# A change to a kernel

A Trainium2 kernel in raw Bass. Each change is traced through the code before it is run; then its result is given, and at the end why.

## The inputs

From the reference program:

~~~python
D_MODEL = 1024
BATCH = 1
SEQ = 256
DEPTH = 1
CHUNK = 64
Q_BLOCK = 128
EPS = 1e-6
FOX_HEADS = 4
FOX_DIM = 128
GDN_HEADS = 4
GDN_DK = 128
GDN_DV = 128
GDN_CONV = 4
SB_HEADS = 4
SB_DIM = 128
MEM_TOKENS = 256
MEM_HEADS = 4
MEM_DIM = 128
D_FF = 2816
FFN_CONV = 3
N_BRANCH = 3
FOX_W = FOX_HEADS * FOX_DIM
GDN_KW = GDN_HEADS * GDN_DK
GDN_VW = GDN_HEADS * GDN_DV
SB_W = SB_HEADS * SB_DIM
MEM_W = MEM_HEADS * MEM_DIM
IN_SPLITS = (
    FOX_W, FOX_W, FOX_W, FOX_HEADS,
    GDN_KW, GDN_KW, GDN_VW, GDN_HEADS, GDN_HEADS, GDN_VW,
    SB_W, SB_W, SB_W,
    N_BRANCH * D_MODEL,
)
N_IN = sum(IN_SPLITS)
D_MIX = D_MODEL
N_ATTN_HEADS = 8
ATTN_HEAD_DIM = 64
D_ATTN = N_ATTN_HEADS * ATTN_HEAD_DIM
D_POOL = D_MIX - D_ATTN
POOL_WINDOWS = (2, 4, 8, 16)
N_POOL_GROUPS = len(POOL_WINDOWS)
POOL_GROUP_DIM = D_POOL // N_POOL_GROUPS
D_IN = 3 * D_ATTN + D_POOL
MOBA_BLOCK = 256
MOBA_TOPK = 3
Q_CHUNK = 32
N_MEM = 256
XA_HEADS = 4
XA_HEAD_DIM = D_MODEL // XA_HEADS
def setup_inputs(seed=0):
    out = dict(first_inputs(seed))
    for name, value in second_inputs(seed + 1).items():
        if name != "x":
            out[name + "_2"] = value
    return out
def setup_inputs(seed=0):
    import zlib
    import numpy as np
    out = dict(_drawn_inputs(seed))
    spreads = {}
    factors = {'norm_mix': 3.277,
     'fox_qnorm': 8.0,
     'fox_knorm': 8.0,
     'gdn_onorm': 6.936,
     'gate_bias': 8.0,
     'norm_xq': 8.0,
     'norm_mem': 8.0,
     'mq_norm': 8.0,
     'mk_norm': 8.0,
     'norm_ffn': 12.602,
     'ffn_conv_b': 24.774,
     'ffn1_pre_g_2': 64.0,
     'ffn1_post_g_2': 64.0,
     'mix_pre_g_2': 48.081,
     'pool_scale_2': 56.432,
     'mix_post_g_2': 54.945,
     'xa_pre_g_2': 8.0,
     'mem_g_2': 6.633,
     'xa_post_g_2': 63.22,
     'ffn2_pre_g_2': 64.0,
     'ffn2_post_g_2': 64.0}
    for name, (base, spread) in spreads.items():
        noise = np.random.default_rng([zlib.crc32(name.encode()), seed]).standard_normal(out[name].shape)
        drawn = base * np.exp(spread * noise) if base else spread * noise
        out[name] = __import__('jax').numpy.asarray(drawn.astype(out[name].dtype))
    for name, factor in factors.items():
        out[name] = (out[name] * factor).astype(out[name].dtype)
    return out
~~~

## The kernel

This version passes the check below. Parts that the changes do not touch are left out, as marked.

~~~python
from contextlib import ExitStack
import numpy as np
import concourse.bass as bass
from concourse import mybir
F32 = mybir.dt.float32
F32R = mybir.dt.float32r
ALU = mybir.AluOpType
ACT = mybir.ActivationFunctionType
AX_X = mybir.AxisListType.X
P = 128
T = 256
NT = T // P
D = 1024
KD = D // P
HD = 128
NH = 4
# ... lines 17 to 25 left out
AHEAD = ('fox', 'mem', 'xa', 'moba')
# ... lines 27 to 38 left out
def param_columns():
    col, n = {}, 0
    for name, rows in [("norm_mix", 8), ("norm_xq", 8), ("norm_mem", 8), ("norm_ffn", 8), ("ffn1_pre_g_2", 8),
                       ("mix_pre_g_2", 8), ("xa_pre_g_2", 8), ("mem_g_2", 8), ("ffn2_pre_g_2", 8),
                       ("gdn_conv", 48), ("fox_qnorm", 1), ("fox_knorm", 1), ("gdn_onorm", 1),
                       ("mq_norm", 1), ("mk_norm", 1)]:
# ... lines 45 to 52 left out
ROUGH = {"lo": 2.29, "hi": 1.92, "add": 1.23, "copy": 1.2, "cv_mul": 0.9, "cv_add": 2.2, "cv_silu": 0.63, "gated": 1.35,
         "ns": 1.06, "nr": 0.42, "nd": 0.66, "nh": 0.95, "nl": 0.48, "resid": 1.22, "gsig": 4.6, "gzs": 4.0, "tables": 1.5,
         "hn_sum": 0.86, "hn_sq": 0.63, "hn_r": 1.3, "hn_mul": 0.75,
# ... lines 56 to 60 left out
         ("sc", "fox"): 1.3, ("sm", "fox"): 1.25, ("ex", "fox"): 0.9, ("pn", "fox"): 0.85, ("pt", "fox"): 0.67,
         ("pc", "fox"): 0.5, ("pv", "fox"): 0.65, ("oc", "fox"): 0.35,
         ("sc", "moba"): 0.65, ("sm", "moba"): 1.5, ("ex", "moba"): 0.95, ("pn", "moba"): 0.85, ("pt", "moba"): 0.67,
         ("pc", "moba"): 0.5, ("pv", "moba"): 0.65, ("oc", "moba"): 0.3, ("ol", "moba"): 0.44,
         ("sc", "mem"): 0.86, ("sm", "mem"): 0.9, ("ex", "mem"): 1.1, ("pn", "mem"): 0.95, ("pt", "mem"): 0.88,
         ("pc", "mem"): 0.6, ("pv", "mem"): 0.86, ("oc", "mem"): 0.35, ("ol", "mem"): 0.44,
         ("sc", "xa"): 1.7, ("sm", "xa"): 0.9, ("ex", "xa"): 1.1, ("pn", "xa"): 0.95, ("pt", "xa"): 0.88,
# ... lines 68 to 72 left out
class Plan:
    def __init__(self):
        self.steps, self.number, self.engine = [], {}, {}
        self.count = {"pe": 0, "act": 0, "dve": 0, "pool": 0}
        self.clock, self.ended = {"pe": 0.0, "act": 0.0, "dve": 0.0, "pool": 0.0}, {}
        self.norm_base, self.chunks, self.bank_read, self.bank_wait, self.ready, self.fresh = {}, [], {}, {}, {}, {}
        self.quartered = set()
    def add(self, engine, name, *args, behind=0.0):
        if name == "lo":
            behind = self.ended["hi", args[0]]
        elif name == "hi" and ("mm", args[0] - RING, 1) in self.ended:
            behind = max(self.ended["mm", args[0] - RING, 1], self.ended["lo", args[0] - RING] + 5.8)
        elif engine == "pe" and name in ("mm", "mma"):
            behind = self.ended["lo", args[0]]
        elif name in ("add", "copy", "cv_mul", "gated", "rows0", "resid"):
            behind = max(end_ for key_, end_ in self.ended.items() if key_[0] == "mm")
        elif name in BEHIND:
            behind = max(behind, self.ended.get((BEHIND[name], *args), 0.0))
        if name == "ns" and args[0] == "mem_g_2":
            behind = self.ended["nd", "norm_mem", 1] + 11.0
        if name == "nl":
            behind = max(end_ for key_, end_ in self.ended.items() if key_[0] == "nh")
        cost = ROUGH.get(name, ROUGH.get((name, *args[:1]), 0.3))
        if name in ("mm", "mma"):
            cost = {"S": 0.8, "A": 2.88, "O": 2.88, "W": 2.82, "V": 2.74, "R": 2.74}[self.chunks[args[0]]["kind"]]
            if name == "mma" or ("mma", *args) in self.ended:
                cost /= 2
        self.clock[engine] = max(self.clock[engine], behind) + cost
        self.ended[(name, *args)] = self.clock[engine] + 0.12
        self.count[engine] += 1
        self.steps.append((engine, name, args))
        self.number[(name, *args)] = self.count[engine]
        self.engine[name] = engine
    def take(self, user, banks, reader):
        self.bank_wait[user] = [r for r in dict.fromkeys(self.bank_read.get(b) for b in banks) if r]
        for b in banks:
            self.bank_read[b] = reader
def build_chunks(w):
# ... lines 111 to 113 left out
    def cols(name, c0, x, banks, evac, **k):
        out.append(dict(kind="A", srcs=[((0, 256), kpn(w[name][:, c0:c0 + 256]))], x=x, banks=banks, evac=evac, **k))
# ... lines 116 to 119 left out
    def wide(name, c0, x, evac, banks=None, **k):
        out.append(dict(kind="W", srcs=[((0, 256), kpn(w[name][:, c0:c0 + 256]))], x=x, banks=banks or two_banks(), evac=evac, **k))
    def vals(name, c0, x, evac, banks=None, halves=(0, 1), **k):
        banks = banks or two_banks()
        for half in halves:
            out.append(dict(kind="V", half=half, srcs=[((0, 512), kpn(w[name][512 * half:512 * half + 512, c0:c0 + 512]))],
                            x=x, banks=banks, evac=evac if half else None, **k))
    def rows(name, n, x, evac, base, order=None):
        for nth, j in enumerate(order or range(n)):
            out.append(dict(kind="R", j=j, first=nth == 0, last=nth == n - 1,
# ... lines 130 to 134 left out
    out.append(dict(kind="S", srcs=[((0, 8), kpn(w[win][:, GB:GB + 8])), ((8, 12), kpn(w[win][:, FF:FF + 4])),
                                    ((12, P), kpn(w[win][:, GZ:GZ + P - 12]))], x="x", banks=(2,), evac="rows"))
    for what, c0 in (("fq", FQ), ("fk", FK)):
        for i in range(2):
            wide(win, c0 + 256 * i, "x", "add", to=what, i=i)
    vals(win, FV, "x", "vcopy", to="fv")
    for what, c0 in (("sq", SQ), ("sk", SK)):
        for i in range(2):
            wide(win, c0 + 256 * i, "x", "add", to=what, i=i)
    vals(win, SV, "x", "vcopy", to="sv")
    for i in range(2):
        wide(win, GZ + 256 * i, "x", "add", to="gz", i=i)
    for i in range(12):
        wide(win, GATES + 256 * i, "x", "add", to="gate", i=i)
    for br in BRANCHES:
        name = ("w_oa", "w_ob", "w_oc")[br]
        for i in range(2):
            out.append(dict(kind="O", srcs=[((0, 512), kpn(w[name][:, 512 * i:512 * i + 512]))], x="y%d" % br, br=br,
                            i=i, banks=(2 * i, 2 * i + 1), evac="gated"))
    rows("w_out", 4, "x", "resid", 4)
    for i in range(2):
        wide("w_mkv", 256 * i, "m1", "add", ((2, 3), (0, 1))[i], to="mk", i=i)
    for i in range(2):
        wide("w_mq", 256 * i, "x", "add", ((2, 3), (0, 1))[i], to="mq", i=i)
    vals("w_mkv", 512, "m1", "vcopy", (6, 7), to="mv")
    def xa_k(i, banks=None):
        wide("xa_wkv_2", 256 * i, "m2", "add", banks, to="xk", i=i)
    def xa_v(i, banks=None):
        vals("xa_wkv_2", 1024 + 512 * i, "m2", "vcopy", banks, to="xv%d" % i)
# ... lines 164 to 178 left out
        rows(down, KF // 2, "h%d" % f, evac, base)
    ffn(0, "w_up", "w_up", "w_down", DFF, "resid", 4)
    xa_k(3, (2, 3))
    ffn(1, "ffn1_w_gate_2", "ffn1_w_up_2", "ffn1_w_down_2", 0, "post", 4)
    xa_v(0, (2, 3))
    win = "w_in_2"
    turn[0] = 0
    for i in range(2):
        wide(win, 1536 + 256 * i, "x", "add", to="pin", i=i)
    for i in (0, 2):
        wide(win, 256 * i, "x", "add", to="qk", i=i)
    vals(win, 1024, "x", "vcopy", to="bv")
    for i in (1, 3):
        wide(win, 256 * i, "x", "add", to="qk", i=i)
    rows("w_out_2", 4, "y5", "post", (2, 3, 0, 1), (2, 3, 0, 1))
    xa_v(1, (4, 5))
    for i in range(4):
        wide("xa_wq_2", 256 * i, "x", "add", ((6, 7), (0, 1), (2, 3), (0, 1))[i], to="xq", i=i)
    rows("xa_wo_2", 4, "y5", "post", 0)
    for ch in out[-2:]:
        ch["by_token"] = True
    first = len(out)
    ffn(2, "ffn2_w_gate_2", "ffn2_w_up_2", "ffn2_w_down_2", 0, "post", 4)
    out[first]["by_token"] = True
    for c in out:
        c.setdefault("name", "")
        c.setdefault("by_token", False)
    return out
def build_plan(chunks):
    pl = Plan()
    pl.chunks = chunks
    n = len(chunks)
    side, late = [], []
    ready = {f"y{br}": [("yl", br)] for br in range(3)}
    for j in range(2):
        ready["ym", j] = [("ol", "mem", 2 * j), ("ol", "mem", 2 * j + 1)]
    finished, long_ = {}, []
    def input_of(step):
# ... lines 217 to 222 stand in the diff
                 "sc": {"moba": ("qk", 2 + args[1] // 4), "xa": ("xq", args[1])}.get(args[0]) if name == "sc" else None,
                 "pv": ({"moba": "bv", "fox": "fv", "mem": "mv", "xa": "xv1"}[args[0]], None) if name == "pv" else None,
                 "z_s": ("sk", 1), "z_o": ("sv", None)}.get(name) or (None, None)
        for c, ch in enumerate(chunks):
            if to and ch.get("to") == to and ch.get("i") == i and ch["evac"]:
                return pl.ended.get(("copy" if i is None else "add", c), 1e9)
        return 0.0
    def fits(chain):
        link_ = chain[0]
        ready_ = finished.get(id(chain), 0.0)
        for s in link_:
            if not callable(s):
                ready_ = max(ready_, input_of(s))
        first_ = "pe" if callable(link_[0]) else link_[0][0]
        if first_ != "pe":
            return ready_ <= max(pl.clock["pe"], pl.clock[first_]) + EARLY
        return ready_ <= pl.clock["pe"] + (EARLY if chain is not long_ else EARLY_LONG)
    def hook(force=False):
        chosen = [chain for chain in side if chain and (force or fits(chain))]
        links = [chain.pop(0) for chain in chosen]
        for i in range(max((len(link_) for link_ in links), default=0)):
            for chain, link_ in zip(chosen, links):
                if i < len(link_):
                    finished[id(chain)] = place(link_[i], finished.get(id(chain), 0.0))
        side[:] = [chain for chain in side if chain]
    def place(s, behind=0.0):
        if callable(s):
            s()
            return max(pl.clock.values())
        pl.add(*s, behind=max(behind, min(input_of(s), 1e8)))
        return behind if s[0] == "pool" else pl.ended[tuple(s[1:])]
    def drain():
        while side:
            hook(True)
    def split(c):
        if c < n:
            pl.add("act", "hi", c)
            pl.add("dve", "lo", c)
    def mm(c, early=True, mid=(), keep=False):
        ch = chunks[c]
# ... lines 263 to 272 left out
        while any(step not in pl.number for step in pl.ready[c]) and side:
# ... lines 274 to 277 left out
        end = {"conv": ("cv_add", c), "vcopy": ("copy", c), "add": ("add", c),
# ... lines 279 to 285 left out
        elif ch["kind"] == "V" and ch["half"] == 0:
            pl.take(("mm", c, 0), ch["banks"], ("copy", c + 1))
        elif ch["kind"] == "R" and ch["first"]:
            e = c
            while not chunks[e]["last"]:
                e += 1
            for t in range(NT):
                pl.take(("mm", c, t), ch["banks"][2 * t:2 * t + 2], end[chunks[e]["evac"]][:1] + (e, t))
# ... lines 294 to 311 left out
        for s in mid:
            place(s)
# ... lines 314 to 320 left out
        elif ev == "conv":
            pl.add("act", "cv_mul", c)
            pl.add("dve", "cv_add", c)
            late.append(("act", "cv_silu", c))
        elif ev == "vcopy" and not keep:
            pl.add("act", "copy", c)
        elif ev == "add" and not keep:
            pl.add("dve", "add", c)
        elif ev == "gate":
            pl.add("dve", "ga", ch["f"], ch["i"])
            late.append(("act", "fs", ch["f"], ch["i"]))
# ... lines 332 to 356 left out
    def quarter(c, part):
        if side or halved(c):
# ... lines 359 to 361 left out
    def norm_after(c):
        return {"w_out": "norm_xq", "w_mo": "norm_ffn", "w_down": "ffn1_pre_g_2", "ffn1_w_down_2": "mix_pre_g_2",
                "w_out_2": "xa_pre_g_2", "xa_wo_2": "ffn2_pre_g_2", "ffn2_w_down_2": None}[chunks[c]["name"]]
    def halved(c):
        return chunks[c]["name"] in ("xa_wo_2", "ffn2_w_down_2") and chunks[c]["last"]
# ... lines 367 to 391 left out
    def seam(c, name, base):
        last_, gate_ = c + 1, c + 2
        pl.ready[c], pl.ready[last_] = ready["y5", chunks[c]["j"]], ready["y5", chunks[last_]["j"]]
        pl.ready[gate_], pl.fresh[gate_], ready["x"] = [], ("nl2", name), None
        pl.norm_base[name] = base
# ... lines 397 to 441 left out
        pl.take(("mm", gate_, 0), chunks[gate_]["banks"], ("ga", chunks[gate_]["f"], chunks[gate_]["i"]))
# ... lines 443 to 449 left out
        pl.add("dve", "ga", chunks[gate_]["f"], chunks[gate_]["i"])
        late.append(("act", "fs", chunks[gate_]["f"], chunks[gate_]["i"]))
    def fill_and_turn(c, name, base):
# ... lines 453 to 456 left out
        if chunks[c]["evac"] == "vcopy":
            pl.add("act", "copy", c)
        else:
            pl.add("dve", "add", c)
    def norm_turn(name, base, into="x"):
        pl.norm_base[name] = base
        for j, ks in enumerate(turns(name)):
# ... lines 464 to 469 left out
    def hn(*jobs):
        links = [[("act", "hn_sq", jobs[0])]]
        for n, job in enumerate(jobs):
            links.append([("pe", "hn_sum", job), ("act", "hn_r", job), ("dve", "hn_mul", job)]
                         + [("act", "hn_sq", after) for after in jobs[n + 1:n + 2]])
        return links
# ... lines 476 to 489 left out
    def heads_of(kind, heads):
        links = [[("pe", "sc", kind, heads[0]), ("dve", "sm", kind, heads[0]), ("act", "ex", kind, heads[0])],
                 [("dve", "pn", kind, heads[0])]]
        for h, nxt in zip(heads, heads[1:] + [None]):
            turn_ = [("pe", "pt", kind, h), ("act", "pc", kind, h)]
            out_ = [("pe", "pv", kind, h), ("act", "oc", kind, h)] + ([("dve", "ol", kind, h)] if kind != "fox" else [])
            if nxt is not None:
                turn_ = [turn_[0], ("pe", "sc", kind, nxt), turn_[1], ("dve", "sm", kind, nxt), ("act", "ex", kind, nxt)]
                out_.insert(1, ("dve", "pn", kind, nxt))
            links += [turn_, out_]
        return links
# ... lines 501 to 517 left out
    side.append([[("pe", "rows0p"), ("dve", "rows1")],
# ... lines 519 to 521 left out
    a += hn("gq0", "gk0", "gq1", "gk1")
    for t in range(2):
        a += gdn(t)
    a += hn("go0", "go1")
    side.append(a)
# ... lines 527 to 529 left out
    b += hn("fq0", "fq1", "fk0", "fk1")
    side.append(b)
# ... lines 532 to 534 left out
    b += heads_of("fox", list(range(NH)))
    if not any(chain is b for chain in side):
        side.append(b)
# ... lines 538 to 544 left out
    if not any(chain is b for chain in side):
        side.append(b)
# ... lines 547 to 553 left out
    drain()
    def blend(*qs):
        for q in qs:
            pl.add("dve", "mix", q)
            pl.add("act", "mixh", q)
            pl.add("dve", "mixl", q)
    for nth, br in enumerate(BRANCHES):
        pl.add("act", "gsig", br)
        mm(c)
        if nth == 0:
            pl.add("act", "yh", BRANCHES[2])
            pl.add("dve", "yl", BRANCHES[2])
        if nth == 2:
            pl.add("act", "tables", "blend")
            blend(0, 1)
        mm(c + 1)
        if nth == 0:
            pl.add("pool", "mem_load")
        if nth == 1:
            pl.add("dve", "premix")
        c += 2
    split(c + LEAD)
    blend(2, 3)
    norm_scale("norm_mem")
    ready["x"] = ("mixl",)
    mm(c, early=False)
    mm(c + 1)
    turn_m1 = [[lambda: norm_turn("norm_mem", 0, "m1")]]
    side.append(turn_m1)
    finished[id(turn_m1)] = pl.ended["nd", "norm_mem", 1]
    mm(c + 2)
    mm(c + 3)
    c += 4
    mm(c)
    fill_and_turn(c + 1, "norm_xq", 4)
    c += 2
    side.append(hn("mk0", "mk1"))
    pl.add("pool", "mem2_load")
    mm(c)
    norm_scale("mem_g_2")
# ... lines 594 to 609 stand in the diff
    mm(c)
    drain()
    mm(c + 1)
    c += 2
    fill_and_turn(c, "norm_ffn", 0)
    c += 1
    pl.add("pool", "gain_load", 0)
    for _ in range(KF + KF // 2):
        mm(c)
        c += 1
    fill_and_turn(c, "ffn1_pre_g_2", 4)
    c += 1
    for _ in range(KF + KF // 2):
        mm(c)
        c += 1
    pl.add("pool", "gain_load", 1)
    mm(c)
    fill_and_turn(c + 1, "mix_pre_g_2", 4)
    c += 2
    pl.add("pool", "pool_tables")
    mm(c)
    pl.add("dve", "pl_cnt")
    mm(c + 1)
    for g in range(4):
        pl.add("pool", "pl_win", g)
    mm(c + 2)
    mm(c + 3)
    c += 4
    for lane in range(2):
        side.append(heads_of("moba", [lane, lane + 2]) + heads_of("moba", [lane + 4, lane + 6]))
    mm(c)
    mm(c + 1)
    pl.take(("pl_mm",), (0, 1), ("pl_l",))
    mm(c + 2, mid=[("pe", "pl_mm"), ("act", "pl_h"), ("dve", "pl_l")])
    mm(c + 3)
    c += 4
    for j in range(2):
        ready["y5", j] = [("ol", "moba", 4 * j + 2), ("ol", "moba", 4 * j + 3)]
# ... lines 648 to 651 left out
    drain()
# ... lines 653 to 658 left out
    for i in range(4):
        mm(c)
        c += 1
        if i < 2:
            side.append(heads_of("xa", [i, i + 2]))
    for j in range(4):
        ready["y5", j] = [("ol", "xa", j)]
    while any(("ol", "xa", 1) == s[1:] for chain in side for link_ in chain for s in link_):
# ... lines 667 to 669 left out
    drain()
# ... lines 671 to 678 left out
def two_blocks_kernel(nc, w, out):
    chunks = build_chunks(w)
    plan = build_plan(chunks)
    COL, n_first, n_cols = param_columns()
    with ExitStack() as fixed:
        def sb(name, shape, dt=F32, stack=fixed):
            return stack.enter_context(nc.sbuf_tensor(name, shape, dt))
# ... lines 686 to 688 left out
        x = sb("x_tok", [P, NT, D])
# ... lines 690 to 747 left out
        xs = sb("xs", [P, NT, D], stack=r2p)
        gain = sb("gain", [P, D], stack=r2p)
# ... lines 750 to 752 left out
        xv_ = sb("xv_", [P, NT, D], stack=r2p)
        r2 = ExitStack()
        mk_ = sb("mk_", [P, NH, T], stack=r2)
        memx = sb("memx", [P, NT, D], stack=r2)
# ... lines 757 to 759 left out
        mq_ = sb("mq_", [P, NH, T], stack=r2)
        S2 = [sb(f"S2{i}", [P, 512], stack=r2) for i in range(2)]
        PT2 = [sb(f"PT2{i}", [P, 512], stack=r2) for i in range(2)]
# ... lines 763 to 785 left out
        def half_of(h):
            return slice(0, D) if h is None else slice(512 * h, 512 * h + 512)
        def row_banks(c, t):
            b = chunks[c]["banks"][2 * t]
# ... lines 790 to 805 left out
        pe_done, act_done, dve_done, pool_done = (sem(s) for s in ("pe_done", "act_done", "dve_done", "pool_done"))
# ... lines 807 to 811 left out
        def at(name, *args):
            return plan.number[(name, *args)]
        landed, used = [], [0] * RING
        for c, ch in enumerate(chunks):
            used[c % RING] += 16 * len(ch["srcs"])
            landed.append(used[c % RING])
        LOG_EXP = "natural_log_exp_and_others"
        last = {ch["name"]: c for c, ch in enumerate(chunks) if ch["kind"] == "R"}
# ... lines 820 to 824 left out
        POSTS = [c for c, ch in enumerate(chunks) if ch["evac"] == "post"]
        def width(ch):
            return {"A": 256, "W": 256, "S": 256, "V": 512, "O": 512, "R": 1024}[ch["kind"]]
        def chunk_of(to, i):
            return max(c for c, ch in enumerate(chunks)
                       if (ch.get("to") == to or ch["evac"] == to) and (i is None or ch.get("i") == i))
        def pair(f, i):
            cg, cu = (c for c, ch in enumerate(chunks) if ch.get("f") == f and ch.get("i") == i)
            return cg, cu
        def run(e, engine, steps):
            n = 0
            for eng, name, args in plan.steps:
                if eng != engine:
                    continue
                if n and engine != "pe" and name not in ("hi", "lo", "nl", "nl2"):
                    e.wait_ge(DONE[engine], n)
                steps[name](*args)
                n += 1
        def gate_row(i):
            return gates[0:4, i, :]
        W2, E2, GBR, EBR = gates[0:4, 0:2, :], gates[0:4, 2:4, :], gate_row(4), gate_row(5)
        SP2, BETA, GLOG, TAIL, ETAIL, EGC, BEGC = gates[0:4, 6:8, :], *(gate_row(i) for i in range(8, 14))
        R12 = gates[0:12, 14, :]
        prow = gates[:, 0:3, 0:P]
        lev_tmp = [gates[:, 15, i * P:(i + 1) * P] for i in range(2)]
        xs1 = gates[:, 16:24, :].rearrange("p a b -> p (a b)").rearrange("p (t d) -> p t d", t=NT)
        BOTH = {"x": xhl, "m1": mhl, "m2": m2hl}
        XHL = {"x": (xh, xl), "m1": (mh, ml), "m2": (m2h, m2l), "ym": (y2h, y2l), "y5": (y5h, y5l),
               "h0": (hh, hl), "h1": (hh, hl), "h2": (hh, hl)}
        for br in range(3):
            XHL[f"y{br}"] = (ybh[br], ybl[br])
        NORM = {"norm_mix": (x, xh, xl), "norm_xq": (x, xh, xl), "norm_ffn": (x, xh, xl), "norm_mem": (memx, mh, ml),
                "ffn1_pre_g_2": (x, xh, xl), "mix_pre_g_2": (x, xh, xl), "xa_pre_g_2": (x, xh, xl),
                "ffn2_pre_g_2": (x, xh, xl), "mem_g_2": (memx, m2h, m2l)}
        TO = {"fq": fq_, "fk": fk_, "sq": sq_, "sk": sk_, "mk": mk_, "mq": mq_, "qk": qk_, "xk": xk_, "xq": qk_,
              "pin": pin, "gz": gz_, "gate": gates, "fv": fv_, "sv": sv_, "mv": mv_, "bv": bv_, "xv0": xv_[:, :, 0:512], "xv1": xv_[:, :, 512:1024]}
        def pcolumn(name, i=0):
            return pcol[:, COL[name] + i:COL[name] + i + 1]
        HN = {}
        for i in range(2):
            s = slice(2 * i, 2 * i + 2)
            HN[f"gq{i}"] = (gq_[:, s, :], gKb, gVb, 7, None, 1.0, float(HD) ** -0.5, None)
            HN[f"gk{i}"] = (gk_[:, s, :], gKb, gVb, 7, None, 1.0, 1.0, None)
# ... lines 868 to 874 stand in the diff
            HN_BEFORE |= dict(zip(jobs[1:], jobs))
        FACTOR = {"fox": 1.0, "mem": float(HD) ** -0.5, "moba": 64.0 ** -0.5, "xa": 256.0 ** -0.5}
        SLOPE = [2.0 ** (-(h + 1)) for h in range(8)]
        def lane(kind, h):
            l = 1 if kind == "fox" else h % 2
            s, pt = {"fox": (S1, PT1), "mem": (S2[l], PT2[l])}.get(kind, (S5[l], PT5[l]))
            return s, pt, 4 + 2 * l, 5 + 2 * l, nmx[l], rsm[l], rrc[l]
        def out_bank(kind, h):
            return lane(kind, h)[3 if kind in AHEAD else 2]
        def span(kind, t):
            if kind in ("fox", "moba"):
                return (slice(0, P), slice(P, P + T))[t]
            return slice(t * T, (t + 1) * T)
        def before(kind, h):
            d = 1 if kind == "fox" else 2
            return h - d if h >= d else None
        def values(kind, h):
            return {"fox": lambda: fv_[:, :, h * HD:(h + 1) * HD], "mem": lambda: mv_[:, :, h * HD:(h + 1) * HD],
                    "moba": lambda: bv_[:, :, h * 64:(h + 1) * 64], "xa": lambda: xv_[:, :, h * 256:(h + 1) * 256]}[kind]()
        def mat(t):
            return t[:, :].rearrange("p (a b) -> p a b", a=2) if len(t.shape) == 2 else t.rearrange("p h t -> p (h t)").rearrange("p (a b) -> p a b", a=2)
        def per_head(t):
            return t.rearrange("p (h e) -> p h e", h=NH)
        def flat(t):
            return t.rearrange("p a b -> p (a b)") if len(t.shape) == 3 else t
        block = fixed.enter_context(nc.Block())
        @block.sync
        def _(sp):
            sp.dma_start(x[:, :, :], w["x"].rearrange("(t p) d -> p t d", p=P)).then_inc(x_in, 16)
            sp.dma_start(prow, w["params"].rearrange("(j r) c -> r j c", r=P)).then_inc(par_in, 16)
            for c, ch in enumerate(chunks):
                if c == 2:
                    with nc.allow_non_contiguous_dma(reason="three numbers a head"):
                        sp.dma_start(per_gate, w["gate_params"]).then_inc(gate_in, 16)
                if c >= RING:
                    sp.wait_ge(dve_done, at("lo", c - RING))
                for (a, b), src in ch["srcs"]:
                    dst = raw[c % RING][:, 0:src.shape[1] * width(ch)].rearrange("p (k n) -> p k n", n=width(ch))
                    sp.dma_start(dst[:, :, a:b], src).then_inc(raw_in[c % RING], 16)
            for t in range(NT):
                for h in range(2):
                    s = half_of(h)
                    sp.wait_ge(dve_done, at("post2", len(chunks) - 1, t, h))
# ... lines 918 to 920 left out
        def _(pool):
# ... lines 922 to 983 left out
            def mem_load():
                pool.wait_ge(pe_done, at("mm", chunk_of("gated", 1) - 4, 1))
                pool.dma_start(memx[:, :, :], w["mem"].rearrange("(t p) d -> p t d", p=P)).then_inc(mem_in, 16)
                pool.memset(small[:, 60:61], 0.0).then_inc(pool_done, 1)
            def gain_load(i):
# ... lines 989 to 993 left out
                pool.dma_start(gain[:, :], w[name].to_broadcast([P, D])).then_inc(gains_in, 16)
# ... lines 995 to 1011 left out
            def pl_win(g):
                pool.wait_ge(dve_done, at("add", chunk_of("pin", g // 2)))
# ... lines 1014 to 1025 left out
        def _(pe):
# ... lines 1027 to 1036 left out
            def multiply(c, part, quarters):
                ch = chunks[c]
# ... lines 1039 to 1043 left out
                for t in () if ch["kind"] == "R" or 0 not in quarters else (part,):
                    for step in plan.bank_wait.get(("mm", c, t), []):
# ... lines 1046 to 1048 left out
                if ch["kind"] in "SA":
# ... lines 1050 to 1055 left out
                    for k in ks:
                        if part == 0 and c in plan.fresh and plan.fresh[c]:
                            pe.wait_ge(dve_done, at(*plan.fresh[c], k))
                        for i, (a, v) in enumerate(((wh, Xh), (wh, Xl), (wl, Xh))):
# ... lines 1060 to 1082 left out
                elif ch["kind"] == "O":
                    for m in quarters:
                        o = (2 * part + m) * P
                        for k in range(NH):
                            for i, (a, v) in enumerate(((wh, Xh), (wh, Xl), (wl, Xh))):
                                ins = pe.matmul(bank(b[part])[:, m * T:(m + 1) * T], a[:, k, o:o + P], v[:, k, :],
                                                start=(k == 0 and i == 0), stop=(k == NH - 1 and i == 2))
                elif ch["kind"] == "V":
                    for kk in [2 * part + q for q in quarters]:
# ... lines 1092 to 1094 left out
                        for t in range(NT):
                            for i, (v, a) in enumerate(((Xh, wh), (Xh, wl), (Xl, wh))):
                                ins = pe.matmul(bank(b[t]), v[:, k, t * P:(t + 1) * P], a[:, kk, :],
                                                start=(k == 0 and i == 0), stop=(k == KD - 1 and i == 2))
                else:
                    if ch["name"] == "w_out" and part == 0:
                        pe.wait_ge(dve_done, at("mixl", ch["j"]))
                    for half in quarters:
                        by_token = ch["last"] or ch["by_token"]
                        t, q = (part, half) if by_token else (half, part)
                        for step in plan.bank_wait.get(("mm", c, half), []) if part == 0 else []:
                            pe.wait_ge(DONE[plan.engine[step[0]]], at(*step))
                        for kk in (0, 1) if by_token else (q,):
                            k = 2 * ch["j"] + kk
                            for nb in (q,) if by_token else (0, 1):
                                for i, (v, a) in enumerate(((Xh, wh), (Xh, wl), (Xl, wh))):
# ... lines 1111 to 1143 left out
            def rows6():
                pe.wait_ge(dve_done, at("rows5"))
                pe.wait_ge(dve_done, at("params_c"))
                for t in range(NT):
                    for j, row in enumerate((BETA, BEGC, ETAIL)):
# ... lines 1149 to 1151 left out
            def hn_sum(job):
                dst, sq, rr, b, *_ = HN[job]
# ... lines 1154 to 1158 left out
                elif job in HN_BEFORE:
                    pe.wait_ge(dve_done, at("hn_mul", HN_BEFORE[job]))
# ... lines 1161 to 1170 left out
            def g_kk(t):
                pe.wait_ge(dve_done, at("g_mask", t))
                pe.wait_ge(dve_done, at("hn_mul", "gk1"))
# ... lines 1174 to 1217 left out
                for h in range(NH):
                    ins = pe.matmul(bank(4)[:, h * P:(h + 1) * P], sel[0:4, h, 0:P], gc[0:4, t * P:(t + 1) * P], start=True, stop=True)
                ins.then_inc(pe_done, 1)
            def r_ws(t, j):
                r = slice(j * CH, (j + 1) * CH)
                pe.wait_ge(act_done, at("g_w", t))
                pe.wait_ge(dve_done, at("g_qg", t))
                if j:
                    pe.wait_ge(dve_done, at("r_s", t, 0))
                for h in range(NH):
                    ins = pe.matmul(bank(4)[r, h * P:(h + 1) * P], gU[:, h, r], gS[:, h, :], start=True, stop=True)
                ins.then_inc(pe_done, 1)
            def r_o(t, j):
                r = slice(j * CH, (j + 1) * CH)
                s = slice(t * P + j * CH, t * P + (j + 1) * CH)
                pe.wait_ge(dve_done, at("r_vn", t, j))
                if j:
                    pe.wait_ge(act_done, at("r_oc", t, 0))
                for h in range(NH):
                    o = bank(5)[:, h * CH:(h + 1) * CH]
                    pair_ = ((gS[:, h, :], gq_[:, h, s]), (gMs0[r, h, :], gAT[r, h, r]))
                    for i, (a, v) in enumerate(pair_ if h % 2 == 0 else pair_[::-1]):
                        pe.matmul(o, a, v, start=(i == 0), stop=(i == 1))
                for h in range(NH):
                    ins = pe.matmul(bank(4)[:, h * P:(h + 1) * P], gKt[r, h, :], gMs0[r, h, :], start=True, stop=True)
                ins.then_inc(pe_done, 1)
            def sc(kind, h):
                s_, pt_, b, *_ = lane(kind, h)
                p = before(kind, h)
                if p is not None and kind in AHEAD:
                    pe.wait_ge(*((dve_done, at("sm", kind, p)) if kind in ("fox", "moba") else (act_done, at("ex", kind, p))))
                elif p is not None:
                    pe.wait_ge(act_done, at("oc", kind, p))
                    if kind != "fox":
                        pe.wait_ge(dve_done, at("ol", kind, p))
                if kind == "fox":
                    pe.wait_ge(dve_done, at("hn_mul", "fk1"))
                    pe.wait_ge(dve_done, at("hn_mul", "gk1"))
                    pe.wait_ge(dve_done, at("heads_apart"))
                elif kind == "mem":
                    pe.wait_ge(dve_done, at("hn_mul", "mq1"))
                    pe.wait_ge(act_done, at("copy", chunk_of("mv", None)))
                elif kind == "moba":
                    pe.wait_ge(dve_done, at("add", chunk_of("qk", 2 + h // 4)))
                else:
                    pe.wait_ge(dve_done, at("add", chunk_of("xq", h)))
                for t in range(NT):
                    q = slice(t * P, (t + 1) * P)
                    o, keys = bank(b)[:, span(kind, t)], slice(0, (t + 1) * P)
                    if kind == "fox":
                        scores, decay = (fq_[:, h, q], fk_[:, h, keys]), (fdec[:, q], picks[:, h, keys])
                        for i, (a, v) in enumerate((decay, scores) if t else (scores, decay)):
                            ins = pe.matmul(o, a, v, start=(i == 0), stop=(i == 1))
                    elif kind == "mem":
                        ins = pe.matmul(o, mq_[:, h, q], mk_[:, h, :], start=True, stop=True)
                    elif kind == "moba":
                        r = slice(64 * (h % 2), 64 * (h % 2) + 64)
                        ins = pe.matmul(o, qk_[r, h // 2, q], qk_[r, 4 + h // 2, keys], start=True, stop=True)
                    else:
                        for k in range(2):
                            ins = pe.matmul(o, qk_[:, 2 * h + k, q], xk_[:, 2 * h + k, :], start=(k == 0), stop=(k == 1))
                ins.then_inc(pe_done, 1)
            def pt(kind, h):
                s_, pt_, b0, b, *_ = lane(kind, h)
                pe.wait_ge(dve_done, at("pn", kind, h))
                p = before(kind, h)
                if p is not None:
                    pe.wait_ge(act_done, at("pc", kind, p))
                    if kind in AHEAD:
                        pe.wait_ge(act_done, at("oc", kind, p))
                        if kind != "fox":
                            pe.wait_ge(dve_done, at("ol", kind, p))
                for kb in range(2):
                    for t in range(NT):
                        if kind in ("fox", "moba"):
                            if kb <= t:
                                o = slice((kb + t) * P, (kb + t + 1) * P)
                                ins = pe.transpose(bank(b)[:, o], s_[:, o], ident[:, :])
                            continue
                        ins = pe.transpose(bank(b)[:, kb * T + t * P:kb * T + (t + 1) * P],
                                           s_[:, t * T + kb * P:t * T + (kb + 1) * P], ident[:, :])
                ins.then_inc(pe_done, 1)
            def pv(kind, h):
                s_, pt_, b, *_ = lane(kind, h)
                b = out_bank(kind, h)
                pe.wait_ge(act_done, at("pc", kind, h))
                if kind in ("mem", "xa", "moba", "fox"):
                    pe.wait_ge(act_done, at("copy", chunk_of({"mem": "mv", "xa": "xv1", "moba": "bv", "fox": "fv"}[kind], None)))
                v = values(kind, h)
                r0 = 64 * (h % 2) if kind == "moba" else 0
                for m in range(2 if kind == "xa" else 1):
                    width_ = 64 if kind == "moba" else P
                    o = bank(b)[r0:r0 + width_, m * T:(m + 1) * T]
                    for kb in range(2):
                        a = v[:, kb, m * P:m * P + width_]
                        if kb and kind in ("fox", "moba"):
                            ins = pe.matmul(bank(b)[r0:r0 + width_, P:T], a, pt_[:, T:T + P], start=False, stop=True)
                        else:
                            ins = pe.matmul(o, a, pt_[:, kb * T:(kb + 1) * T], start=(kb == 0), stop=(kb == 1))
                ins.then_inc(pe_done, 1)
            def z_s(h):
                if h:
                    pe.wait_ge(act_done, at("z_oc", h - 1))
                else:
                    pe.wait_ge(act_done, at("oc", "fox", NH - 1))
                    pe.wait_ge(dve_done, at("add", chunk_of("sk", 1)))
# ... lines 1324 to 1332 left out
            def z_o(h):
                pe.wait_ge(act_done, at("z_x", h))
                pe.wait_ge(act_done, at("copy", chunk_of("sv", None)))
                pe.matmul(bank(6)[:, 0:T], sv_[:, 0, h * HD:(h + 1) * HD], S1[:, 0:T], start=True, stop=False)
                pe.matmul(bank(6)[:, P:T], sv_[:, 1, h * HD:(h + 1) * HD], S1[:, T:T + P], start=False, stop=True).then_inc(pe_done, 1)
# ... lines 1338 to 1347 left out
        def _(act):
# ... lines 1349 to 1387 left out
            def root(t, sum_, bias):
                link(act.activation(rn[:, t:t + 1], sum_[:, t:t + 1], ACT.Ln, bias=bias, scale=1.0 / D))
                act.activation(rn[:, t:t + 1], rn[:, t:t + 1], ACT.Exp, scale=-0.5).then_inc(act_done, 1)
            def nh(name, j):
                act.wait_ge(pe_done, at("nt", name, j))
                act.wait_ge(dve_done, at("params_c"))
                for k in turns(name)[j]:
                    ins = act.activation(NORM[name][1][:, k, :], turned(name, k), ACT.Copy, scale=pcolumn(name, k))
                ins.then_inc(act_done, 1)
            def nh2(name, t, j):
                act.wait_ge(pe_done, at("nt2", name, t, j))
                s = slice(t * P, (t + 1) * P)
                for k in turns(name)[j]:
                    ins = act.activation(NORM[name][1][:, k, s], turned(name, k)[:, s], ACT.Copy, scale=pcolumn(name, k))
# ... lines 1402 to 1413 left out
            def cv_mul(c):
                i = chunks[c]["i"]
                act.wait_ge(pe_done, at("mm", c, 1))
                dst = (gq_, gk_, gv_)[i // 2]
                for m in range(2):
                    ins = act.activation(dst[:, 2 * (i % 2) + m, :], bank(chunks[c]["banks"][0])[:, m * T:(m + 1) * T], ACT.Copy,
                                         scale=pcolumn("gdn_conv", 3 * 12 + 2 * i + m))
                ins.then_inc(act_done, 1)
            def cv_silu(c):
                i = chunks[c]["i"]
# ... lines 1424 to 1426 left out
            def copy(c):
                ch = chunks[c]
                act.wait_ge(pe_done, at("mm", c, 1))
                for t in range(NT):
                    ins = act.activation(TO[ch["to"]][:, t, :], bank(ch["banks"][t]), ACT.Copy)
                ins.then_inc(act_done, 1)
            def gzs():
                act.wait_ge(dve_done, at("add", chunk_of("gz", 1)))
# ... lines 1435 to 1437 left out
            def gsig(br):
                g = gates[:, 8 * br:8 * br + 8, :]
                act.wait_ge(dve_done, at("add", chunk_of("gate", 11)))
                for f in range(8):
                    ins = act.activation(g[:, f, :], g[:, f, :], ACT.Sigmoid, bias=pcolumn("gate_bias", 8 * br + f))
                ins.then_inc(act_done, 1)
            def hn_sq(job):
                dst, sq, rr, b, *_ = HN[job]
                if job[0] in "fm":
                    act.wait_ge(dve_done, at("add", chunk_of(job[:2], int(job[2]))))
                act.activation(mat(sq), dst, ACT.Square).then_inc(act_done, 1)
            def hn_r(job):
                dst, sq, rr, b, g, inv, f, gate = HN[job]
                act.wait_ge(pe_done, at("hn_sum", job))
                if job in HN_BEFORE:
                    act.wait_ge(dve_done, at("hn_mul", HN_BEFORE[job]))
# ... lines 1454 to 1479 left out
            def ex(kind, h):
                s_, pt_, b, b2, nm, rs, rc = lane(kind, h)
                act.wait_ge(dve_done, at("sm", kind, h))
                f = FACTOR[kind]
                if before(kind, h) is not None:
                    act.wait_ge(pe_done, at("pt", kind, before(kind, h)))
# ... lines 1486 to 1490 left out
            def pc(kind, h):
                s_, pt_, b0, b, *_ = lane(kind, h)
                act.wait_ge(pe_done, at("pt", kind, h))
# ... lines 1494 to 1497 left out
            def oc(kind, h):
# ... lines 1499 to 1502 left out
                elif kind == "mem":
# ... lines 1504 to 1510 left out
            def z_e(h):
# ... lines 1512 to 1516 left out
                f = float(HD) ** -0.5
# ... lines 1518 to 1528 left out
            def yh(br):
                act.wait_ge(pe_done, at("z_o", NH - 1))
                act.wait_ge(dve_done, at("hn_mul", "fk1"))
                if br == 1:
                    act.wait_ge(dve_done, at("hn_mul", "go1"))
# ... lines 1534 to 1537 left out
            def ca(i):
# ... lines 1539 to 1542 left out
                for a, c in enumerate((cg, cu)):
                    for m in range(2):
                        f = a * KF + 2 * i + m
                        ins = act.activation(CA[i % 2][:, a, m * T:(m + 1) * T], bank(chunks[c]["banks"][0])[:, m * T:(m + 1) * T],
                                             ACT.Identity, scale=pcolumn("ffn_conv", 2 * 2 * KF + f), bias=pcolumn("ffn_conv_b", f))
# ... lines 1548 to 1574 left out
            def pl_h():
                act.wait_ge(pe_done, at("pl_mm"))
                for g in range(4):
                    ins = act.activation(y5h[:, 4 + g, :], pool_bank(g), ACT.Copy, scale=pcolumn("pool_scale_2", g))
# ... lines 1579 to 1581 left out
        def _(dve):
# ... lines 1583 to 1590 left out
            def params_c():
                dve.wait_ge(pe_done, at("params"))
                link(dve.tensor_copy(pcol[:, :], bank(3)[:, 0:3 * P]))
                dve.tensor_scalar(gsc, pcolumn("fox_qnorm"), float(HD) ** -0.5, None, ALU.mult).then_inc(dve_done, 1)
# ... lines 1595 to 1598 left out
            def first_half(t):
                dve.tensor_scalar(eb[:, t:t + 1], ms[:, t:t + 1], 1.0 / D, EPS, ALU.mult, ALU.add).then_inc(dve_done, 1)
# ... lines 1601 to 1606 left out
            def nl(name, k):
                dve.wait_ge(act_done, at("nh", name, turn_of(name, k)))
                _, h_, l_ = NORM[name]
                dve.scalar_tensor_tensor(l_[:, k, :], turned(name, k), pcolumn(name, k), h_[:, k, :], ALU.mult, ALU.subtract).then_inc(dve_done, 1)
            def nl2(name, t, k):
# ... lines 1612 to 1614 left out
                dve.scalar_tensor_tensor(l_[:, k, s], turned(name, k)[:, s], pcolumn(name, k), h_[:, k, s], ALU.mult,
                                         ALU.subtract).then_inc(dve_done, 1)
            def rows0():
                dve.wait_ge(pe_done, at("mm", chunk_of("rows", None), 1))
                dve.tensor_copy(R12, bank(chunks[chunk_of("rows", None)]["banks"][0])[0:12, 0:T]).then_inc(dve_done, 1)
# ... lines 1620 to 1654 left out
            def cv_add(c):
                i = chunks[c]["i"]
                dve.wait_ge(act_done, at("cv_mul", c))
                dst = (gq_, gk_, gv_)[i // 2]
                for s in (1, 2, 3):
                    for m in range(2):
                        d = dst[:, 2 * (i % 2) + m, s:T]
                        ins = dve.scalar_tensor_tensor(d, bank(chunks[c]["banks"][0])[:, m * T:(m + 1) * T - s],
                                                       pcolumn("gdn_conv", (3 - s) * 12 + 2 * i + m), d, ALU.mult, ALU.add)
# ... lines 1664 to 1666 left out
            def hn_mul(job):
                dst, sq, rr, b, g, inv, f, gate = HN[job]
# ... lines 1669 to 1724 left out
            def sm(kind, h):
                s_, pt_, b, b2, nm, rs, rc = lane(kind, h)
                dve.wait_ge(pe_done, at("sc", kind, h))
                if before(kind, h) is not None:
                    dve.wait_ge(pe_done, at("pt", kind, before(kind, h)))
# ... lines 1730 to 1744 left out
            def pn(kind, h):
                s_, pt_, b, b2, nm, rs, rc = lane(kind, h)
# ... lines 1747 to 1751 left out
            def ol(kind, h):
                b = out_bank(kind, h)
                dve.wait_ge(act_done, at("oc", kind, h))
                if kind == "mem":
# ... lines 1756 to 1782 left out
            def gated(c):
                ch = chunks[c]
# ... lines 1785 to 1803 left out
            def post0(c, t, h=None):
# ... lines 1805 to 1807 left out
                f = 0.5 if chunks[c]["name"] in ("ffn1_w_down_2", "ffn2_w_down_2") else 1.0
# ... lines 1809 to 1814 left out
            def cd(i):
                dve.wait_ge(act_done, at("ca", i))
                for s in (1, 2):
                    for a, c in enumerate(pair(0, i)):
                        for m in range(2):
                            d = CA[i % 2][:, a, m * T + s:(m + 1) * T]
                            ins = dve.scalar_tensor_tensor(d, bank(chunks[c]["banks"][0])[:, m * T:(m + 1) * T - s],
                                                           pcolumn("ffn_conv", (2 - s) * 2 * KF + a * KF + 2 * i + m), d,
# ... lines 1823 to 1826 left out
            def halves(c):
                b = chunks[c]["banks"][0]
                return banks[:, b:b + 2, :].rearrange("p m (h t) -> p m t h", h=2)
            def add(c):
                ch = chunks[c]
                dve.wait_ge(pe_done, at("mm", c, 1))
                i = 2 * ch["i"]
                if ch["to"] == "gate" and i == 0:
                    dve.wait_ge(pool_done, at("consts2"))
                dve.tensor_reduce(TO[ch["to"]][:, i:i + 2, :], halves(c), AX_X, ALU.add).then_inc(dve_done, 1)
# ... lines 1837 to 1855 left out
            def pl_l():
                dve.wait_ge(act_done, at("pl_h"))
                for g in range(4):
                    ins = dve.scalar_tensor_tensor(y5l[:, 4 + g, :], pool_bank(g), pcolumn("pool_scale_2", g), y5h[:, 4 + g, :],
# ... lines 1860 to 1864 left out
def kernel(**inputs):
# ... lines 1866 to 1871 left out
    for name, r in col.items():
        rows = flat.pop(name).reshape(-1, P)
        packed[r:r + len(rows)] = rows
    flat["params"] = packed
    flat["gate_params"] = np.stack([flat.pop(k)[0] for k in ("fox_fbias", "gdn_a_log", "gdn_dt_bias")], axis=1)
# ... lines 1877 to 1881 left out
    out = nc.dram_tensor("out", (T, D), F32, kind="ExternalOutput").ap()
    two_blocks_kernel(nc, w, out)
    r = run_bass_kernel_spmd(nc, [arrays], core_ids=[0])
    return r.results[0]["out"].reshape(1, T, D)
~~~

## The check

Each version is built for the chip and then run in the instruction-level simulator with its race detector on. The run must end, and the outputs must be finite and agree with the reference within bounds. A version can fail by a data race, a semaphore race, a deadlock, NaN or inf, wrong values, a read of memory that it has not written, or a refusal by the build. The simulator fills memory that was never written with NaN and refuses most reads of bytes that still belong to an earlier tile.

## Change 1, to the kernel above

~~~diff
--- before.py
+++ after.py
@@ -217,6 +217,8 @@
         engine, name, *args = step
         if name == "hn_sum" and args[0] == "mk0":
             return pl.ended.get(("nl", "norm_xq", KD - 1), 1e9)
+        if name == "sc" and args[0] == "mem":
+            return pl.ended.get(("hn_mul", f"mq{args[1] // 2}"), 1e9)
         if name == "g_dec":
             return pl.ended.get(("heads_apart",), 1e9)
         to, i = {"hn_sq": (str(args[0])[:2], int(str(args[0])[2:] or 0)) if name == "hn_sq" else None,
@@ -594,16 +596,17 @@
     mm(c + 1)
     c += 2
     drain()
-    side.append(hn("mq0", "mq1"))
     turn_m2 = [[lambda: norm_turn("mem_g_2", 0, "m2")]]
     side.append(turn_m2)
+    side.append(hn("mq0", "mq1"))
     finished[id(turn_m2)] = max(pl.ended["nd", "mem_g_2", 1], pl.ended["add", c - 1])
+    for lane in range(2):
+        side.append(heads_of("mem", [lane, lane + 2]))
     mm(c)
     mm(c + 1)
     c += 2
-    drain()
-    for lane in range(2):
-        side.append(heads_of("mem", [lane, lane + 2]))
+    while turn_m2:
+        place(turn_m2.pop(0)[0])
     mm(c)
     mm(c + 1)
     c += 2
@@ -868,7 +871,7 @@
             HN[f"go{i}"] = (gq_[:, s, :], gKb, gVb, 4, pcolumn("gdn_onorm"), 1.0 / HD, 1.0, gz_[:, s, :])
             HN[f"fq{i}"] = (fq_[:, s, :], S1, PT1, 6, gsc, 1.0 / HD, 1.0, None)
             HN[f"fk{i}"] = (fk_[:, s, :], S1, PT1, 6, pcolumn("fox_knorm"), 1.0 / HD, 1.0, None)
-            HN[f"mq{i}"] = (mq_[:, s, :], S2[0], PT2[0], 4, pcolumn("mq_norm"), 1.0 / HD, 1.0, None)
+            HN[f"mq{i}"] = (mq_[:, s, :], xv_[:, 0, 0:512], xv_[:, 0, 512:D], 4, pcolumn("mq_norm"), 1.0 / HD, 1.0, None)
             HN[f"mk{i}"] = (mk_[:, s, :], S2[0], PT2[0], 4, pcolumn("mk_norm"), 1.0 / HD, 1.0, None)
         HN_BEFORE = {}
         for jobs in (("gq0", "gk0", "gq1", "gk1", "go0", "go1"), ("fq0", "fq1", "fk0", "fk1"), ("mk0", "mk1", "mq0", "mq1")):
~~~

### Trace

1. Hunks in diff order.
 - `input_of` gains a case: `sc` of "mem" head h is ready at planned `hn_mul mq{h//2}`.
 - The plan places `turn_m2` ahead of `hn("mq0","mq1")` in `side`. It appends both mem head chains before the two next `mm` calls, drops the `drain()` after them, and instead empties only `turn_m2`.
 - `HN["mq0"]` and `HN["mq1"]` move scratch from `S2[0]`, `PT2[0]` to `xv_[:, 0, 0:512]` and `xv_[:, 0, 512:D]`. The bank stays 4 and the shape stays [128, 512].

2. Which chunks are the two `mm` calls? `build_chunks` emits mk 0,1, then mq 0,1, then `vals("w_mkv", 512, "m1", "vcopy", (6, 7), to="mv")`, which is two V chunks. The plan spends `mm(c)`, `fill_and_turn(c + 1, "norm_xq", 4)` on mk and the next pair on mq. The pair at the change is therefore the two mv halves. Before the change, mem heads were appended only after both halves and after a full `drain()` of the mq norms.

3. New scratch operands. `mat(sq)` on a two-dimensional view takes the `p (a b)` branch with a=2, giving [128, 2, 256], which matches `mq_[:, s, :]`. These are SBUF views for ACT, PE and DVE. `hn_sq` writes before `hn_sum` reads. The printed real uses of `xv_` are `copy` for xv0 and xv1, whose chunks come later, and the reads of `pv` for "xa" behind it. `xv_` stands in stack `r2p` apart from `r2`; what else lies over it is in left-out lines. Nothing printed conflicts.

4. PSUM bank 4: mq norms use it, and lane 0 heads use `4 + 2 * l` = 4. Does `sc` overwrite the norm sum? In `sc`, kind "mem": `pe.wait_ge(dve_done, at("hn_mul", "mq1"))`. That orders it behind the final reader. Lane 1 uses bank 6, which mv also uses, and `pe.wait_ge(act_done, at("copy", chunk_of("mv", None)))` covers that. Memory is protected, but both waits now demand plan positions that `drain()` used to provide.

5. Is `sc mem 0` planned after `hn_mul mq1`? Links of the mq chain are:
 - L0 = [hn_sq mq0];
 - L1 = [hn_sum mq0, hn_r mq0, hn_mul mq0, hn_sq mq1];
 - L2 = [hn_sum mq1, hn_r mq1, hn_mul mq1].
 
 Each hook pops at most one link per chain. L2 fits when `finished` of this chain is at most PE clock + EARLY. `finished` is the planned end of hn_sq mq1, which was placed with `behind` = end of hn_mul mq0, so it is later than that end. The head link [sc, sm, ex] has `finished` 0, and `input_of(sc mem 0)` is the end of hn_mul mq0, since 0//2 = 0; head 1 also gives mq0. Its threshold is the smaller one, so whenever L2 fits, the head link fits too. It is taken in the same hook or an earlier one.

6. Same hook, by hand. The hook places by index i across chains:
 - i=0: hn_sum mq1, sc mem 0, sc mem 1 on PE;
 - i=1: hn_r mq1 on ACT, sm mem 0 and sm mem 1 on DVE;
 - i=2: hn_mul mq1 on DVE, ex on ACT.
 
 DVE order is then sm mem 0, ..., hn_mul mq1. `sm` waits `pe.wait_ge(dve... )`'s counterpart, `dve.wait_ge(pe_done, at("sc", kind, h))`; `sc` waits for `hn_mul mq1`. `run` issues each engine strictly in plan order, so DVE never reaches hn_mul mq1. This is a cycle.

7. Earlier hook: `sc mem 0` precedes `hn_sum mq1` in the PE stream. PE stops for hn_mul mq1, which needs hn_sum mq1 behind it on PE. This is again a cycle. A forced hook (`hook(True)`) pops the first link of every chain, so with L0, L1 or L2 still present it also puts sc no later than L2's hook. The left-out hook calls in `mm` cannot alter this relation, because both chains enter `side` before any of them. Only `long_` changes EARLY, and the printed lines do not bind it to either chain.

8. Second demand: the wait on `copy` of mv. If sc is planned between mv parts, PE waits for an ACT copy that itself waits for `mm(c, 1)`, later on PE. How many hooks fall inside is in left-out lines; this would be one more cycle of the same kind.

9. `turn_m2` replacement: `place(turn_m2.pop(0)[0])` calls the lambda. If the chain was already taken, the list is empty and the loop does nothing. An emptied list left in `side` is skipped by `if chain` and filtered out. No fault follows.

10. Weighing: scratch, banks 4 and 6 and the m2 turn show no fault. The plan's readiness test names mq0 while the emitted wait names mq1, and every placement rule puts sc/sm ahead of hn_mul mq1. The forecast is a hang of PE and DVE on each other, expected on every schedule.

Verdict before the run: it deadlocks (chance of passing: 5 in 100).

### Result

The version deadlocked.

~~~text
DeadlockException: Deadlock detected!
simulate(): machine quiescent with 11 timeline(s) still parked — deadlock:
  Core 0: DVE waits for PE, PE waits for DVE.
  Core 0: DVE is stuck at I-10607 (TensorReduce, kernel.py:1743): pe_done (Sem100) is 258 and must be >= 259. PE I-3082 (Matmult, kernel.py:1275) would add 1, but comes 2 instructions after I-3080, where PE is stuck; 367 more instructions would add to it.
  Core 0: PE is stuck at I-3080 (EventSemaphore, just before kernel.py:1275): dve_done (Sem102) is 210 and must be >= 213. DVE I-10609 (TensorScalarPtr, kernel.py:1746) would add 1, but comes 1 instruction after I-10607, where DVE is stuck; 405 more instructions would add to it.
  Core 0: SP is stuck at I-165 (DMACopy, kernel.py:916): dve_done (Sem102) is 210 and must be >= 217. DVE I-10609 (TensorScalarPtr, kernel.py:1746) would add 1, but comes 1 instruction after I-10607, where DVE is stuck; 405 more instructions would add to it.
  Core 0: PL is stuck at I-584 (DMACopy, kernel.py:997): dve_done (Sem102) is 210 and must be >= 240. DVE I-10609 (TensorScalarPtr, kernel.py:1746) would add 1, but comes 1 instruction after I-10607, where DVE is stuck; 405 more 
~~~

## Trying a fix

Steps 6 and 8 hold. PE, stuck at I-3080, has dve_done 210 and needs 213, the `hn_mul mq1` wait in `sc`. DVE is stuck at I-10607, the `TensorReduce` of `sm`, with pe_done 258 of 259. The readiness case must cover both waits, `mq1` and the mv copy, because banks 4 and 6 need them.

~~~diff
--- before.py
+++ after.py
@@ -219,5 +219,6 @@
             return pl.ended.get(("nl", "norm_xq", KD - 1), 1e9)
         if name == "sc" and args[0] == "mem":
-            return pl.ended.get(("hn_mul", f"mq{args[1] // 2}"), 1e9)
+            return max([pl.ended.get(("hn_mul", "mq1"), 1e9)]
+                       + [pl.ended.get(("copy", v), 1e9) for v, ch in enumerate(chunks) if ch.get("to") == "mv" and ch["evac"]])
         if name == "g_dec":
             return pl.ended.get(("heads_apart",), 1e9)
~~~

An unforced hook now leaves both mem chains alone until `hn_mul mq1` and the mv `copy` are in the plan, so each wait of `sc` names an earlier step. The early queueing, the `xv_` scratch and the missing `drain()` stay. Two risks remain: a forced hook could still pop a head beside an unfinished mq link, though four chunks likely give the three links room, and left-out lines could put live data under `xv_`, which the deadlock would have hidden. Chance of passing: 80 in 100.

The patched version passed the check.

The run confirms that testing readiness against `mq1` and the mv `copy` cures the deadlock; the patched version was not run on a chip. It adds no wait, since `sc` already emitted both. No run tested the mv part alone or showed step 8's cycle. The mv part of the test gives up no head start, since the wait in `sc` already holds every mem head behind the mv `copy`. By the printed lines `sc` of head 0, which writes bank 4, might drop the mv wait, which `pv` repeats. "Four chunks likely" guesses at left-out hook calls.

## Why change 1 failed

The deciding rule comes from the code: `run` issues each engine in plan order, so a wait hangs when the step it names cannot be reached until the waiting step has finished. Planning every named step before the waiting step is enough to exclude that. Before the change, `drain()` stood ahead of the head chains and supplied that for `hn_mul mq1`, and the two `mm` calls supplied it for the mv `copy`. The Trainium skill's architecture page gives each engine its own instruction stream, synchronised only by semaphores, so a chip would hang too.

The trace in hindsight. Steps 5 and 6 decided it, and they hold: the readiness test names mq0, the wait names mq1, and the same-hook order puts `sm` before `hn_mul mq1`. The counts fit step 6's order, though a different step at 212 is not excluded. Step 6's quote "`pe.wait_ge(dve... )`'s counterpart" is garbled; the line meant is `dve.wait_ge(pe_done, at("sc", kind, h))`. Step 4 is wrong to credit `drain()` with both plan positions: the mv `copy` was planned by the second of the two `mm` calls, ahead of that `drain()`. Step 3 partly, and steps 7 and 8, rested on left-out lines. Step 8's second cycle, through the mv copy, was never shown by a run. The patched version excludes it in unforced hooks by planning every mem head after that copy.

To carry over. When a change replaces a `drain()` with a planner readiness test, compare that test with every wait the step emits, semaphore by semaphore. If one wait names a later step than the test does, walk each engine's order for a cycle.
